# A change to a kernel

A Trainium2 kernel in Tile for eight cores. Each change is traced through the code before it is run; then its result is given, and at the end why.

## The reference

~~~python
import math
import jax, jax.numpy as jnp
from jax import lax
import numpy as np
D_MODEL = 1024
BATCH = 1
SEQ = 1024
DEPTH = 1
N_ATTN_HEADS = 4
ATTN_HEAD_DIM = 64
ATTN_V_DIM = 2 * ATTN_HEAD_DIM
ATTN_QK_WIDTH = N_ATTN_HEADS * 2 * ATTN_HEAD_DIM
ATTN_WIDTH = N_ATTN_HEADS * ATTN_V_DIM
ROPE_THETA = 10000.0
Q_BLOCK = 128
CONV_WIDTH = 512
CONV_SIZE = 3
PEER_HEADS = 8
PEER_N_KEYS = 128
PEER_N_EXPERTS = PEER_N_KEYS * PEER_N_KEYS
PEER_HALF_DIM = 128
PEER_TOPK = 16
TOKEN_CHUNK = 128
NORM_EPS = 1e-6
IN_SIZES = (ATTN_QK_WIDTH, ATTN_QK_WIDTH, ATTN_WIDTH, CONV_WIDTH, CONV_WIDTH, CONV_WIDTH, D_MODEL, D_MODEL)
IN_WIDTH = 2 * ATTN_QK_WIDTH + ATTN_WIDTH + 3 * CONV_WIDTH + 2 * D_MODEL
kernel_name = "hybrid_diffattn_shortconv_peer_block"
def rmsnorm(x, w):
    xf = x.astype(jnp.float32)
    y = xf * lax.rsqrt(jnp.mean(xf * xf, axis=-1, keepdims=True) + NORM_EPS)
    return (y * w.astype(jnp.float32)).astype(x.dtype)
def rope_tables(seq, dim):
    inv_freq = 1.0 / (ROPE_THETA ** (jnp.arange(0, dim, 2, dtype=jnp.float32) / dim))
    ang = jnp.arange(seq, dtype=jnp.float32)[:, None] * inv_freq[None, :]
    ang = jnp.concatenate([ang, ang], axis=-1)
    return jnp.cos(ang), jnp.sin(ang)
def apply_rope(t, cos, sin):
    half = t.shape[-1] // 2
    t1, t2 = t[..., :half], t[..., half:]
    rot = jnp.concatenate([-t2, t1], axis=-1)
    c = cos[None, :, None, None, :].astype(t.dtype)
    s = sin[None, :, None, None, :].astype(t.dtype)
    return t * c + rot * s
def diff_attention(q, k, v, lam):
    b, s, h, _, dh = q.shape
    scale = 1.0 / math.sqrt(dh)
    nb = s // Q_BLOCK
    qb = jnp.moveaxis(q.reshape(b, nb, Q_BLOCK, h, 2, dh), 1, 0)
    def block(qblk):
        sc = jnp.einsum('bqhmd,bkhmd->bhmqk', qblk, k).astype(jnp.float32) * scale
        p = jax.nn.softmax(sc, axis=-1)
        diff = p[:, :, 0] - lam * p[:, :, 1]
        return jnp.einsum('bhqk,bkhe->bqhe', diff.astype(v.dtype), v)
    out = lax.map(block, qb)
    return jnp.moveaxis(out, 0, 1).reshape(b, s, h, v.shape[-1])
def short_conv(z, conv_w):
    c = z.shape[-1]
    return lax.conv_general_dilated(
        z, conv_w.reshape(CONV_SIZE, 1, c).astype(z.dtype), window_strides=(1,),
        padding=((CONV_SIZE // 2, CONV_SIZE // 2),),
        dimension_numbers=('NWC', 'WIO', 'NWC'), feature_group_count=c)
def mixer_block(xn, w_in, lq1, lk1, lq2, lk2, subln_w, conv_w, w_pa, w_pb, w_o, cos, sin, lambda_init):
    b, s, _ = xn.shape
    proj = xn @ w_in
    offs, acc = [], 0
    for sz in IN_SIZES[:-1]:
        acc += sz
        offs.append(acc)
    q, k, v, bg, cg, xc, ga, gb = jnp.split(proj, offs, axis=-1)
    q = apply_rope(q.reshape(b, s, N_ATTN_HEADS, 2, ATTN_HEAD_DIM), cos, sin)
    k = apply_rope(k.reshape(b, s, N_ATTN_HEADS, 2, ATTN_HEAD_DIM), cos, sin)
    v = v.reshape(b, s, N_ATTN_HEADS, ATTN_V_DIM)
    lam = (jnp.exp(jnp.sum(lq1.astype(jnp.float32) * lk1.astype(jnp.float32)))
           - jnp.exp(jnp.sum(lq2.astype(jnp.float32) * lk2.astype(jnp.float32))) + lambda_init)
    attn = diff_attention(q, k, v, lam)
    attn = rmsnorm(attn, subln_w) * (1.0 - lambda_init)
    y_attn = attn.reshape(b, s, ATTN_WIDTH) @ w_pa
    y_conv = (bg * short_conv(cg * xc, conv_w)) @ w_pb
    merged = jax.nn.sigmoid(ga) * y_attn + jax.nn.sigmoid(gb) * y_conv
    return merged @ w_o
def peer_ffn(hn, w_query, sub_keys, expert_u, expert_v):
    b, s, d = hn.shape
    chunks = hn.reshape(-1, TOKEN_CHUNK, d)
    def chunk(xc):
        c = xc.shape[0]
        q = (xc @ w_query).reshape(c, PEER_HEADS, 2, PEER_HALF_DIM)
        sc = jnp.einsum('chpd,hpnd->chpn', q, sub_keys).astype(jnp.float32)
        s1, i1 = lax.top_k(sc[:, :, 0], PEER_TOPK)
        s2, i2 = lax.top_k(sc[:, :, 1], PEER_TOPK)
        cand = (s1[..., :, None] + s2[..., None, :]).reshape(c, PEER_HEADS, PEER_TOPK * PEER_TOPK)
        cidx = (i1[..., :, None] * PEER_N_KEYS + i2[..., None, :]).reshape(c, PEER_HEADS, PEER_TOPK * PEER_TOPK)
        top, pos = lax.top_k(cand, PEER_TOPK)
        eidx = jnp.take_along_axis(cidx, pos, axis=-1)
        g = jax.nn.softmax(top, axis=-1)
        u = expert_u[eidx]
        a = jax.nn.gelu(jnp.einsum('chkd,cd->chk', u, xc), approximate=False)
        vv = expert_v[eidx]
        return jnp.einsum('chk,chkd->cd', (g.astype(a.dtype) * a), vv)
    out = lax.map(chunk, chunks)
    return out.reshape(b, s, d)
def setup_float32(seed: int = 0) -> dict:
    key = jax.random.key(0)
    ks = jax.random.split(key, 20)
    f32 = jnp.float32
    n = lambda k, shape, sc: jax.random.normal(k, shape, f32) * sc
    return {
        "x": n(ks[0], (BATCH, SEQ, D_MODEL), 1.0),
        "attn_norm_w": 1.0 + n(ks[1], (DEPTH, D_MODEL), 0.01),
        "w_in": n(ks[2], (DEPTH, D_MODEL, IN_WIDTH), D_MODEL ** -0.5),
        "lambda_q1": n(ks[3], (DEPTH, ATTN_HEAD_DIM), 0.1),
        "lambda_k1": n(ks[4], (DEPTH, ATTN_HEAD_DIM), 0.1),
        "lambda_q2": n(ks[5], (DEPTH, ATTN_HEAD_DIM), 0.1),
        "lambda_k2": n(ks[6], (DEPTH, ATTN_HEAD_DIM), 0.1),
        "subln_w": 1.0 + n(ks[7], (DEPTH, ATTN_V_DIM), 0.01),
        "conv_w": n(ks[8], (DEPTH, CONV_SIZE, CONV_WIDTH), CONV_SIZE ** -0.5),
        "w_proj_attn": n(ks[9], (DEPTH, ATTN_WIDTH, D_MODEL), ATTN_WIDTH ** -0.5),
        "w_proj_conv": n(ks[10], (DEPTH, CONV_WIDTH, D_MODEL), CONV_WIDTH ** -0.5),
        "w_out": n(ks[11], (DEPTH, D_MODEL, D_MODEL), D_MODEL ** -0.5),
        "ffn_norm_w": 1.0 + n(ks[12], (DEPTH, D_MODEL), 0.01),
        "w_query": n(ks[13], (DEPTH, D_MODEL, PEER_HEADS * 2 * PEER_HALF_DIM), D_MODEL ** -0.5),
        "sub_keys": n(ks[14], (DEPTH, PEER_HEADS, 2, PEER_N_KEYS, PEER_HALF_DIM), PEER_HALF_DIM ** -0.5),
        "expert_u": n(ks[15], (DEPTH, PEER_N_EXPERTS, D_MODEL), D_MODEL ** -0.5),
        "expert_v": n(ks[16], (DEPTH, PEER_N_EXPERTS, D_MODEL), PEER_HEADS ** -0.5),
        "final_norm_w": 1.0 + n(ks[17], (D_MODEL,), 0.01),
    }
def reference_float32(x, attn_norm_w, w_in, lambda_q1, lambda_k1, lambda_q2, lambda_k2, subln_w, conv_w,
              w_proj_attn, w_proj_conv, w_out, ffn_norm_w, w_query, sub_keys, expert_u, expert_v,
              final_norm_w):
    cos, sin = rope_tables(x.shape[1], ATTN_HEAD_DIM)
    h = x
    for l in range(DEPTH):
        lambda_init = 0.8 - 0.6 * math.exp(-0.3 * l)
        xn = rmsnorm(h, attn_norm_w[l])
        h = h + mixer_block(xn, w_in[l], lambda_q1[l], lambda_k1[l], lambda_q2[l], lambda_k2[l],
                            subln_w[l], conv_w[l], w_proj_attn[l], w_proj_conv[l], w_out[l],
                            cos, sin, lambda_init)
        hn = rmsnorm(h, ffn_norm_w[l])
        h = h + peer_ffn(hn, w_query[l], sub_keys[l], expert_u[l], expert_v[l])
    return rmsnorm(h, final_norm_w)
_drawn_inputs = setup_float32
def setup_float32(seed=0):
    import zlib
    import numpy as np
    out = dict(_drawn_inputs(seed))
    spreads = {}
    factors = {'attn_norm_w': 2.833,
     'lambda_q1': 12.741,
     'lambda_q2': 64.0,
     'subln_w': 40.488,
     'ffn_norm_w': 28.192,
     'final_norm_w': 33.034,
     'lambda_k1': 3.14}
    for name, (base, spread) in spreads.items():
        noise = np.random.default_rng([zlib.crc32(name.encode()), seed]).standard_normal(out[name].shape)
        drawn = base * np.exp(spread * noise) if base else spread * noise
        out[name] = __import__('jax').numpy.asarray(drawn.astype(out[name].dtype))
    for name, factor in factors.items():
        out[name] = (out[name] * factor).astype(out[name].dtype)
    return out
def setup_inputs():
    return {k: jnp.asarray(v).astype(jnp.bfloat16) for k, v in setup_float32(0).items()}
def reference(**inputs):
    out = reference_float32(**{k: v.astype(jnp.float32) for k, v in inputs.items()})
    return jax.tree.map(lambda v: v.astype(jnp.bfloat16), out)
~~~

## The kernel

This version passes the check below.

~~~python
import numpy as np
import concourse.bass as bass
from concourse import mybir
BF = mybir.dt.bfloat16
F16 = mybir.dt.float16
F32 = mybir.dt.float32
FR = mybir.dt.float32r
U32 = mybir.dt.uint32
ALU = mybir.AluOpType
ACTF = mybir.ActivationFunctionType
AX = mybir.AxisListType
GRP = [list(range(8))]
CORES = ("core_a", "core_b", "hbm")
def input_shard_spec():
    return {"expert_u": (None, CORES, None), "expert_v": (None, CORES, None)}
def _tables():
    inv = 1.0 / (10000.0 ** (np.arange(0, 64, 2, dtype=np.float32) / np.float32(64)))
    ang = np.arange(1024, dtype=np.float32)[:, None] * inv[None, :].astype(np.float32)
    ang = np.concatenate([ang, ang], axis=-1).astype(np.float32)
    c, s = np.cos(ang).T, np.sin(ang).T
    c2 = np.concatenate([c * 0.125, c], 0).astype(np.float32)
    s2 = np.concatenate([s * 0.125, s], 0).astype(np.float32)
    sign = np.where((np.arange(128) % 64) < 32, -1.0, 1.0).astype(np.float32)
    s2 = s2 * sign[:, None]
    perm = np.zeros((128, 128), np.float32)
    for p in range(128):
        perm[p ^ 32, p] = 1.0
    ident = np.eye(128, dtype=np.float32)
    iota16 = np.repeat(np.arange(128, dtype=np.float32)[:, None], 16, 1).reshape(-1)
    iotar = np.repeat(np.arange(16, dtype=np.float32), 128)
    sel = np.zeros((128, 240), np.float32)
    for p in range(128):
        sel[p, 112 + p % 16] = 1.0
    return c2, s2, perm, ident, iota16, iotar, sel
def kernel(tc, ins, outs):
    nc = tc.nc
    c2, s2, perm_np, ident_np, iota16_np, iotar_np, sel_np = _tables()
    out = outs[0]
    d_c = nc.inline_tensor(c2.astype(np.float16), name="tabc")
    d_s = nc.inline_tensor(s2.astype(np.float16), name="tabs")
    d_perm = nc.inline_tensor(perm_np, name="tabperm")
    d_id = nc.inline_tensor(ident_np, name="tabid")
    d_small = nc.inline_tensor(np.broadcast_to(np.concatenate([iota16_np, iotar_np])[None], (128, 4096)).copy(), name="tabiota")
    d_sel = nc.inline_tensor(sel_np, name="tabsel")
    pid = nc.sync.partition_id()
    pida = nc.scalar.partition_id()
    persist = tc.alloc_tile_pool(name="persist", bufs=1, side="left")
    uT = persist.tile([128, 8, 2048], BF, name="uT")
    keysT = persist.tile([128, 16, 128], BF, name="keysT")
    hnTs = persist.tile([128, 8, 128], F16, name="hnTs")
    h_sb = persist.tile([128, 1024], F32, name="h_sb")
    x_own = persist.tile([128, 1024], BF, name="x_own")
    idf = persist.tile([128, 128], F32, name="idf")
    idh = persist.tile([128, 128], F16, name="idh")
    sel = persist.tile([128, 240], BF, name="sel")
    fwr = persist.tile([128, 1024], BF, name="fwr")
    fnr = persist.tile([128, 1024], BF, name="fnr")
    eps = persist.tile([128, 1], F32, name="eps")
    small = persist.tile([128, 64], F32, name="small")
    lamt = persist.tile([128, 4, 64], BF, name="lamt")
    subw = persist.tile([128, 1], BF, name="subw")
    nc.vector.memset(eps[:], 1e-6)
    mhalf = persist.tile([128, 1], F32, name="mhalf")
    nc.vector.memset(mhalf[:], -0.5)
    post = tc.alloc_tile_pool(name="post", bufs=1, side="left")
    wts = tc.alloc_tile_pool(name="wts", bufs=1, side="left")
    wpa = wts.tile([128, 4, 1024], BF, name="wpa")
    wpb = wts.tile([128, 4, 1024], BF, name="wpb")
    wout = wts.tile([128, 8, 1024], BF, name="wout")
    inp = tc.alloc_tile_pool(name="inp", bufs=1, side="left")
    attn = tc.alloc_tile_pool(name="attn", bufs=1, side="right")
    ps = tc.alloc_tile_pool(name="ps1", bufs=1, space=bass.MemoryType.PSUM)
    def pst(nm, tag, shape=(128, 512), dt=F32):
        return ps.tile(list(shape), dt, name=nm, tag=tag, bufs={"s": 3, "pj": 2, "st": 2, "mr": 1}[tag])
    def HS(hf):
        return slice(hf * 512, (hf + 1) * 512)
    xT = inp.tile([128, 8, 1024], BF, name="xT")
    w16 = inp.tile([128, 8, 768], F16, name="w16")
    wb = w16[:].bitcast(BF)
    anw = inp.tile([128, 8], BF, name="anw")
    ropec = inp.tile([128, 1024], F16, name="ropec")
    ropes = inp.tile([128, 1024], F16, name="ropes")
    permr = inp.tile([128, 128], FR, name="permr")
    ones = inp.tile([128, 128], BF, name="ones")
    cwb = attn.tile([128, 3], BF, name="cwb")
    x0 = ins["x"][0]
    wv = ins["w_in"][0].rearrange("(k p) c -> p k c", p=128)
    def wload(eng, off, base, n, idx):
        eng.dma_start(out=wb[:, :, off:off + n], in_=wv[:, :, bass.ds(base + idx * n, n)])
    with tc.manual_schedule(engines={mybir.EngineType.SP, mybir.EngineType.Activation}):
        with nc.allow_non_contiguous_dma(reason="small"):
            nc.scalar.dma_start(out=anw[:], in_=ins["attn_norm_w"][0].rearrange("(k p) -> p k", p=128))
        wload(nc.scalar, 0, 0, 64, pida)
        wload(nc.scalar, 64, 512, 64, pida)
        nc.scalar.dma_start(out=permr[:].bitcast(F32), in_=d_perm[:, :])
        for k in range(8):
            nc.sync.dma_start_transpose(out=xT[:, k, :], in_=x0[:, k * 128:(k + 1) * 128])
        wload(nc.sync, 128, 1024, 128, pid // 2)
        nc.sync.dma_start(out=ropec[:], in_=d_c[:, :])
        nc.sync.dma_start(out=ropes[:], in_=d_s[:, :])
        nc.sync.dma_start(out=idf[:], in_=d_id[:, :])
        wload(nc.sync, 256, 1536, 64, pid)
        wload(nc.sync, 320, 2048, 64, pid)
        wload(nc.sync, 448, 2560, 64, pid)
        with nc.allow_non_contiguous_dma(reason="small"):
            nc.sync.dma_start(out=cwb[64:128, :], in_=ins["conv_w"][0].rearrange("j c -> c j")[bass.ds(pid * 64, 64), :])
        wload(nc.sync, 512, 3072, 128, pid)
        wload(nc.sync, 640, 4096, 128, pid)
        for k in range(8):
            nc.sync.dma_start_transpose(out=uT[:, k, :], in_=ins["expert_u"][0][:, k * 128:(k + 1) * 128])
        nc.sync.dma_start_transpose(out=keysT[:].rearrange("p a b -> p (a b)"),
                                    in_=ins["sub_keys"][0].rearrange("h q n d -> (h q n) d"))
        for i, nm in enumerate(["lambda_q1", "lambda_k1", "lambda_q2", "lambda_k2"]):
            nc.sync.dma_start(out=lamt[:, i, :], in_=ins[nm][0:1, :].to_broadcast([128, 64]))
        with nc.allow_non_contiguous_dma(reason="small"):
            nc.sync.dma_start(out=subw[:], in_=ins["subln_w"][0].rearrange("(p o) -> p o", o=1))
        nc.sync.dma_start(out=wpa[:], in_=ins["w_proj_attn"][0].rearrange("(k p) n -> p k n", p=128))
        for R in range(8):
            nc.sync.dma_start(out=wpb[16 * R:16 * R + 16], in_=ins["w_proj_conv"][0][64 * R:64 * R + 64, :].rearrange("(c i) n -> i c n", i=16))
        nc.sync.dma_start(out=x_own[:], in_=x0[bass.ds(pid * 128, 128), :])
        nc.sync.dma_start(out=wout[:], in_=ins["w_out"][0].rearrange("(k p) n -> p k n", p=128))
        nc.sync.dma_start(out=fwr[:], in_=ins["ffn_norm_w"][0:1, :].to_broadcast([128, 1024]))
        nc.sync.dma_start(out=fnr[:], in_=ins["final_norm_w"].rearrange("(o n) -> o n", o=1).to_broadcast([128, 1024]))
    nc.vector.memset(ones[:], 1.0 / 1024)
    nc.gpsimd.memset(w16[:, :, 384:448], 0.0)
    def wscale(eng, a, b):
        eng.tensor_tensor(out=w16[:, :, a:b], in0=wb[:, :, a:b], in1=anw[:].unsqueeze(2).to_broadcast([128, 8, b - a]), op=ALU.mult)
    PT = attn.tile([128, 8, 1024], F16, name="PT")
    PTb = PT[:].bitcast(BF)
    ssp = [pst("ssp", "pj") for _ in range(2)]
    qkp = [pst("qkp", "s") for _ in range(2)]
    wscale(nc.vector, 0, 128)
    for k in range(8):
        xsq = PTb[:, k, :]
        if k in (1, 3, 5):
            nc.scalar.activation(xsq, xT[:, k, :], ACTF.Square)
        else:
            nc.vector.tensor_tensor(out=xsq, in0=xT[:, k, :], in1=xT[:, k, :], op=ALU.mult)
        for hf in range(2):
            nc.tensor.matmul(ssp[hf][:], lhsT=ones[:], rhs=PTb[:, k, HS(hf)], start=(k == 0), stop=(k == 7))
        for hf in range(2):
            nc.tensor.matmul(qkp[hf][:], lhsT=w16[:, k, 0:128], rhs=xT[:, k, HS(hf)], start=(k == 0), stop=(k == 7))
    Rb = attn.tile([128, 1024], F32, name="Rb")
    def t1(nm, dt=F32):
        return attn.tile([128, 1024], dt, name=nm, tag="t1", bufs=4)
    sse = t1("sse")
    tq = t1("tq", FR)
    uq = t1("uq")
    wq_ = t1("wq_")
    qT = attn.tile([128, 1024], FR, name="qT")
    kT = attn.tile([128, 1024], FR, name="kT")
    Rm = attn.tile([128, 1024], F32, name="Rm")
    o128 = attn.tile([128, 1], F32, name="o128")
    rc = attn.tile([128, 8], F32, name="rc")
    vaug = attn.tile([128, 8, 130], F16, name="vaug")
    nc.gpsimd.memset(kT[64:65, :].bitcast(F32), -1.0)
    nc.gpsimd.memset(vaug[:, :, 128:130], 1.0)
    nc.gpsimd.memset(o128[:], 1.0 / 128)
    with tc.manual_schedule(engines={mybir.EngineType.PE, mybir.EngineType.DVE, mybir.EngineType.Pool}):
        wscale(nc.vector, 128, 256)
        for hf in range(2):
            nc.scalar.activation(sse[:, HS(hf)], ssp[hf][:], ACTF.Ln, bias=eps[:], scale=1.0)
        for hf in range(2):
            nc.scalar.activation(Rb[:, HS(hf)], sse[:, HS(hf)], ACTF.Exp, scale=-0.5)
        vps = [pst("vp", "s"), pst("vp", "mr")]
        for hf in range(2):
            for i in range(4):
                for k in range(8):
                    nc.tensor.matmul(vps[hf][:, i * 128:(i + 1) * 128], lhsT=xT[:, k, hf * 512 + i * 128:hf * 512 + (i + 1) * 128], rhs=w16[:, k, 128:256],
                                     start=(k == 0), stop=(k == 7))
        wscale(nc.vector, 256, 384)
        nc.vector.tensor_copy(idh[:], idf[:])
        rots = []
        for hf in range(2):
            nc.vector.tensor_tensor(out=tq[:, HS(hf)], in0=qkp[hf][:], in1=Rb[:, HS(hf)], op=ALU.mult)
            rot = pst("rot", "st")
            nc.tensor.matmul(rot[:], lhsT=permr[:], rhs=tq[:, HS(hf)], start=True, stop=True)
            nc.gpsimd.tensor_tensor(out=uq[:, HS(hf)], in0=tq[:, HS(hf)].bitcast(F32), in1=ropec[:, HS(hf)], op=ALU.mult)
            rots.append(rot)
        rcp = pst("rcp", "s")
        for i in range(8):
            nc.tensor.matmul(rcp[:, i:i + 1], lhsT=Rb[:, i * 128:(i + 1) * 128], rhs=o128[:], start=True, stop=True)
        nc.scalar.copy(rc[:], rcp[:, 0:8])
        for hf in range(2):
            nc.vector.tensor_tensor(out=wq_[:, HS(hf)], in0=rots[hf][:], in1=ropes[:, HS(hf)], op=ALU.mult)
            nc.vector.tensor_tensor(out=kT[0:64, HS(hf)], in0=uq[64:128, HS(hf)], in1=wq_[64:128, HS(hf)], op=ALU.add)
            nc.vector.tensor_tensor(out=qT[0:64, HS(hf)], in0=uq[0:64, HS(hf)], in1=wq_[0:64, HS(hf)], op=ALU.add)
        wscale(nc.gpsimd, 448, 512)
        nc.gpsimd.tensor_copy(Rm[0:64, :], Rb[0:64, :])
        nc.gpsimd.tensor_tensor(out=Rm[64:128, :], in0=Rb[64:128, :], in1=Rb[64:128, :], op=ALU.mult)
        wscale(nc.gpsimd, 512, 640)
        wscale(nc.gpsimd, 640, 768)
    for hf in range(2):
        for i in range(4):
            nc.scalar.activation(vaug[:, hf * 4 + i, 0:128], vps[hf][:, i * 128:(i + 1) * 128], ACTF.Copy, scale=rc[:, hf * 4 + i:hf * 4 + i + 1])
    mz = attn.tile([128, 8, 65], BF, name="mz")
    nc.gpsimd.memset(mz[:], 0.0)
    m2 = attn.tile([128, 8, 2], F32, name="m2")
    o_sb = attn.tile([128, 8, 128], F16, name="o_sb")
    def rowmax(hf):
        bs = slice(4 * hf, 4 * hf + 4)
        for i in range(4 * hf, 4 * hf + 4):
            for kh in range(2):
                sp = pst("sp", "s")
                nc.tensor.matmul(sp[:], lhsT=qT[0:64, i * 128:(i + 1) * 128], rhs=kT[0:64, HS(kh)], start=True, stop=True)
                nc.vector.reduce_max(m2[:, i, kh:kh + 1], sp[:], axis=AX.X)
        nc.vector.tensor_tensor(out=mz[:, bs, 64:65], in0=m2[:, bs, 0:1], in1=m2[:, bs, 1:2], op=ALU.max)
        mrow = pst("mrow", "mr")
        for i in range(4 * hf, 4 * hf + 4):
            nc.tensor.matmul(mrow[0:65, (i % 4) * 128:(i % 4 + 1) * 128], lhsT=mz[:, i, :], rhs=idh[:], start=True, stop=True)
        nc.scalar.copy(qT[64:65, HS(hf)], mrow[64:65, :])
    def expst(hf):
        for j in range(8):
            stp = pst("stp", "st")
            nc.tensor.matmul(stp[:], lhsT=kT[0:65, j * 128:(j + 1) * 128], rhs=qT[0:65, HS(hf)], start=True, stop=True)
            nc.scalar.activation(PT[:, j, HS(hf)], stp[:], ACTF.Exp)
    def pv(hf):
        for i in range(4 * hf, 4 * hf + 4):
            op_ = pst("op_", "s")
            for j in range(8):
                nc.tensor.matmul(op_[:, 0:129], lhsT=PT[:, j, i * 128:(i + 1) * 128], rhs=vaug[:, j, 0:129], start=(j == 0), stop=(j == 7))
            ri = attn.tile([128, 1], F32, name="ri", bufs=2)
            nc.vector.reciprocal(ri[:], op_[:, 128:129])
            nc.vector.tensor_scalar(out=o_sb[:, i, :], in0=op_[:, 0:128], scalar1=ri[:], scalar2=None, op0=ALU.mult)
    def proj(a, b, hf):
        p = pst("pj", "pj")
        for k in range(8):
            nc.tensor.matmul(p[:], lhsT=w16[:, k, a:b], rhs=xT[:, k, HS(hf)], start=(k == 0), stop=(k == 7))
        return p
    O = post.tile([128, 8, 128], F16, name="O")
    cvr = post.tile([128, 4, 128], F16, name="cvr")
    thr = post.tile([128, 2, 8, 128], F16, name="thr")
    bps = [proj(256, 384, hf) for hf in range(2)]
    rowmax(0)
    bc = t1("bc")
    z = attn.tile([128, 1028], FR, name="z")
    nc.gpsimd.memset(z[:, 0:1].bitcast(F32), 0.0)
    nc.gpsimd.memset(z[:, 1025:1028].bitcast(F32), 0.0)
    nc.gpsimd.memset(z[0:64, 1:1025].bitcast(F32), 0.0)
    dg = attn.tile([128, 3, 128], FR, name="dg")
    nc.gpsimd.memset(dg[:].bitcast(F32), 0.0)
    cwf = attn.tile([128, 3], F32, name="cwf")
    nc.gpsimd.tensor_copy(cwf[64:128, :], cwb[64:128, :])
    for j in range(3):
        nc.gpsimd.tensor_scalar(out=dg[64:128, j, 0:64], in0=idf[64:128, 64:128], scalar1=cwf[64:128, j:j + 1], scalar2=None, op0=ALU.mult)
    for hf in range(2):
        nc.vector.tensor_tensor(out=bc[:, HS(hf)], in0=bps[hf][:], in1=Rm[:, HS(hf)], op=ALU.mult)
        p = proj(384, 512, hf)
        nc.vector.tensor_tensor(out=z[64:128, 1 + hf * 512:513 + hf * 512], in0=p[64:128, :], in1=bc[64:128, HS(hf)], op=ALU.mult)
    rowmax(1)
    expst(0)
    pv(0)
    expst(1)
    pv(1)
    with tc.collective(replica_groups=GRP, shared_outs=[O[:]], sems=1, stream="o") as cc:
        n0 = cc.remote_dma_broadcast_einops(O[:], o_sb[:], remote_sem=cc.sems[0], rearrange="R p S e -> S p R e")
        cc.wait_inc(cc.sems[0], n0, acquire=[O[:]])
    lp = post.tile([128, 2, 64], F32, name="lp")
    nc.gpsimd.tensor_tensor(out=lp[:], in0=lamt[:, 0::2, :], in1=lamt[:, 1::2, :], op=ALU.mult)
    nc.vector.reduce_sum(small[:, 0:2], lp[:], axis=AX.X)
    nc.scalar.activation(small[:, 2:4], small[:, 0:2], ACTF.Exp)
    nc.vector.tensor_tensor(out=small[:, 4:5], in0=small[:, 3:4], in1=small[:, 2:3], op=ALU.subtract)
    nc.vector.tensor_scalar(out=small[:, 5:6], in0=small[:, 4:5], scalar1=-0.2, scalar2=None, op0=ALU.add)
    subs = post.tile([128, 1], F32, name="subs")
    nc.vector.tensor_scalar(out=subs[:], in0=subw[:], scalar1=0.8, scalar2=None, op0=ALU.mult)
    th = attn.tile([128, 2, 1024], F16, name="th")
    cv = attn.tile([64, 1024], F16, name="cv")
    tg = [t1("tg") for g in range(2)]
    def gate(g, hf):
        p = proj(512 + 128 * g, 640 + 128 * g, hf)
        nc.vector.tensor_tensor(out=tg[g][:, HS(hf)], in0=p[:], in1=Rb[:, HS(hf)], op=ALU.mult)
        nc.scalar.activation(th[:, g, HS(hf)], tg[g][:, HS(hf)], ACTF.Tanh, scale=0.5)
    def gsend_th(g):
        with tc.collective(replica_groups=GRP, shared_outs=[thr[:, g]], sems=1, stream="g") as cc:
            n0 = cc.remote_dma_broadcast_einops(thr[:, g], th[:, g, :].rearrange("p (s t) -> p s t", s=8), remote_sem=cc.sems[0], rearrange="R p S t -> S p R t")
            cc.wait_inc(cc.sems[0], n0, acquire=[thr[:, g]])
    with tc.manual_schedule(engines={mybir.EngineType.PE, mybir.EngineType.DVE, mybir.EngineType.Activation}):
        gate(1, 0)
        gate(1, 1)
        gsend_th(1)
        for hf in range(2):
            cvp = pst("cvp", "pj")
            for j in range(3):
                nc.tensor.matmul(cvp[:], lhsT=dg[:, j, :], rhs=z[:, hf * 512 + j:hf * 512 + j + 512], start=(j == 0), stop=(j == 2))
            nc.vector.scalar_tensor_tensor(out=cv[:, HS(hf)], in0=cvp[0:64, :], scalar=1.0 / 16, in1=bc[0:64, HS(hf)], op0=ALU.mult, op1=ALU.mult)
        with tc.collective(replica_groups=GRP, shared_outs=[cvr[:]], sems=1, stream="g") as cc:
            n0 = cc.remote_dma_broadcast_einops(cvr[:], cv[:].rearrange("p (s t) -> p s t", s=8), remote_sem=cc.sems[0], rearrange="R (c i) S t -> S (R i) c t", sizes={"c": 4})
            cc.wait_inc(cc.sems[0], n0, acquire=[cvr[:]])
        gate(0, 0)
        dif = post.tile([128, 4, 128], F32, name="dif")
        nc.vector.scalar_tensor_tensor(out=dif[:], in0=O[:, 1::2, :], scalar=small[:, 5:6], in1=O[:, 0::2, :], op0=ALU.mult, op1=ALU.add)
        dsq = post.tile([128, 4, 128], F32, name="dsq", tag="mh", bufs=2)
        nc.vector.scalar_tensor_tensor(out=dsq[:], in0=dif[:], scalar=1.0 / 128, in1=dif[:], op0=ALU.mult, op1=ALU.mult)
        nc.vector.reduce_sum(small[:, 8:12], dsq[:], axis=AX.X)
        nc.vector.tensor_scalar(out=small[:, 12:16], in0=small[:, 8:12], scalar1=1e-6, scalar2=None, op0=ALU.add)
        gate(0, 1)
        nc.gpsimd.tensor_tensor(out=small[:, 16:20], in0=small[:, 12:16], in1=mhalf[:].to_broadcast([128, 4]), op=ALU.pow)
        gsend_th(0)
        at16 = post.tile([128, 4, 128], F16, name="at16")
        nc.vector.tensor_tensor(out=at16[:], in0=dif[:], in1=small[:, 16:20].unsqueeze(2).to_broadcast([128, 4, 128]), op=ALU.mult)
        atp = pst("atp", "st", (128, 4, 128), F16)
        for k in range(4):
            nc.tensor.transpose(atp[:, k, :], at16[:, k, :], idh[:])
        atT = post.tile([128, 4, 128], F16, name="atT")
        nc.vector.tensor_scalar(out=atT[:], in0=atp[:], scalar1=subs[:], scalar2=None, op0=ALU.mult)
        yb = post.tile([128, 1024], F32, name="yb")
        yaps = []
        for hf in range(2):
            yap = pst("yap", "s")
            for r in range(4):
                for k in range(4):
                    nc.tensor.matmul(yap[:, r * 128:(r + 1) * 128], lhsT=wpa[:, k, hf * 512 + r * 128:hf * 512 + (r + 1) * 128], rhs=atT[:, k, :], start=(k == 0), stop=(k == 3))
            yaps.append(yap)
        for hf in range(2):
            ycp = pst("ycp", "pj")
            for r in range(4):
                for k in range(4):
                    nc.tensor.matmul(ycp[:, r * 128:(r + 1) * 128], lhsT=wpb[:, k, hf * 512 + r * 128:hf * 512 + (r + 1) * 128], rhs=cvr[:, k, :], start=(k == 0), stop=(k == 3))
            nc.vector.scalar_tensor_tensor(out=yb[:, HS(hf)], in0=thr[:, 1].rearrange("p r t -> p (r t)")[:, HS(hf)], scalar=1.0, in1=ycp[:], op0=ALU.add, op1=ALU.mult)
        mg = post.tile([128, 8, 128], F16, name="mg")
        for hf in range(2):
            sl = HS(hf)
            mgt = post.tile([128, 512], F32, name="mgt", tag="mh", bufs=2)
            nc.vector.scalar_tensor_tensor(out=mgt[:], in0=thr[:, 0].rearrange("p r t -> p (r t)")[:, sl], scalar=1.0, in1=yaps[hf][:], op0=ALU.add, op1=ALU.mult)
            nc.vector.scalar_tensor_tensor(out=mg[:, hf * 4:hf * 4 + 4, :].rearrange("p r t -> p (r t)"), in0=mgt[:], scalar=1.0 / 16, in1=yb[:, sl], op0=ALU.mult, op1=ALU.add)
        junk = post.tile([128, 512], BF, name="junk")
        hps = [pst("hp", "st"), pst("hp", "st")]
        for rh in range(2):
            for hf in range(2):
                for r in range(4 * rh, 4 * rh + 4):
                    nc.tensor.matmul(hps[hf][:], lhsT=mg[:, r, :], rhs=wout[:, r, HS(hf)], start=(r == 0), stop=(r == 7))
        for hf in range(2):
            nc.vector.scalar_tensor_tensor(out=h_sb[:, HS(hf)], in0=hps[hf][:], scalar=8.0, in1=x_own[:, HS(hf)], op0=ALU.mult, op1=ALU.add)
            nc.scalar.activation(junk[:], h_sb[:, HS(hf)], ACTF.Square, scale=1.0 / 32, accum_out=small[:, 20 + hf:21 + hf])
        nc.vector.tensor_scalar(out=small[:, 23:24], in0=small[:, 20:21], scalar1=small[:, 21:22], scalar2=1e-6, op0=ALU.add, op1=ALU.add)
        nc.gpsimd.tensor_tensor(out=small[:, 22:23], in0=small[:, 23:24], in1=mhalf[:], op=ALU.pow)
        hn16 = post.tile([128, 1024], F16, name="hn16")
        for hf in range(2):
            nc.vector.scalar_tensor_tensor(out=hn16[:, HS(hf)], in0=h_sb[:, HS(hf)], scalar=small[:, 22:23], in1=fwr[:, HS(hf)], op0=ALU.mult, op1=ALU.mult)
            hnp = pst("hnp", "s", (128, 4, 128), F16)
            for k in range(4):
                nc.tensor.transpose(hnp[:, k, :], hn16[:, (hf * 4 + k) * 128:(hf * 4 + k + 1) * 128], idh[:])
            nc.scalar.copy(hnTs[:, hf * 4:hf * 4 + 4, :], hnp[:])
    inp.release()
    wts.release()
    post.release()
    attn.release()
    ps.release()
    wvp = tc.alloc_tile_pool(name="wvp", bufs=1, side="right", reuse_waits="tile")
    wqs = wvp.tile([128, 8, 2048], BF, name="wqs", tag="wv")
    hnT = wvp.tile([128, 8, 8, 128], F16, name="hnT", tag="hnT")
    with tc.collective(replica_groups=GRP, shared_outs=[hnT[:]], sems=1) as cc:
        n0 = cc.remote_dma_broadcast_einops(hnT[:], hnTs[:], remote_sem=cc.sems[0], repeat="R p k t -> S p R k t")
        cc.wait_inc(cc.sems[0], n0, acquire=[hnT[:]])
    for q4 in range(4):
        nc.sync.dma_start(out=wqs[:, :, q4 * 512:(q4 + 1) * 512], in_=ins["w_query"][0].rearrange("(k p) n -> p k n", p=128)[:, :, q4 * 512:(q4 + 1) * 512])
    ffn = tc.alloc_tile_pool(name="ffn", bufs=1, side="left", reuse_waits="tile")
    iota16 = ffn.tile([128, 128, 16], BF, name="iota16")
    iotar = ffn.tile([128, 16, 16, 8], BF, name="iotar")
    nc.gpsimd.dma_start(out=iota16[:].rearrange("p a b -> p (a b)"), in_=d_small[:, 0:2048])
    nc.gpsimd.dma_start(out=iotar[:].rearrange("p a b c -> p (a b c)"), in_=d_small[:, 2048:4096])
    nc.gpsimd.dma_start(out=sel[:], in_=d_sel[:, :])
    A = ffn.tile([128, 16, 1024], BF, name="A")
    psU = tc.alloc_tile_pool(name="psU", bufs=1, space=bass.MemoryType.PSUM, reuse_waits="tile")
    psS = tc.alloc_tile_pool(name="psS", bufs=1, space=bass.MemoryType.PSUM, reuse_waits="tile")
    gat = tc.alloc_tile_pool(name="gat", bufs=1, side="left", reuse_waits="tile")
    qTp = gat.tile([128, 16, 128], F16, name="qTp")
    sps = psS.tile([128, 16, 128], F32, name="sps")
    for q4 in range(4):
        qp = psU.tile([128, 512], F32, name="qp", tag="o%d" % (q4 % 2), bufs=2)
        for m in range(4):
            hpi = q4 * 4 + m
            for k in range(8):
                nc.tensor.matmul(qp[:, m * 128:(m + 1) * 128], lhsT=wqs[:, k, hpi * 128:(hpi + 1) * 128], rhs=hnTs[:, k, :], start=(k == 0), stop=(k == 7))
        nc.scalar.copy(qTp[:, q4 * 4:q4 * 4 + 4, :].rearrange("p a b -> p (a b)"), qp[:, 0:512])
        for m in range(4):
            hpi = q4 * 4 + m
            nc.tensor.matmul(sps[:, hpi, :], lhsT=qTp[:, hpi, :], rhs=keysT[:, hpi, :], start=True, stop=True)
    V = wvp.tile([128, 16, 1024], BF, name="V", tag="wv")
    for a4 in range(4):
        nc.sync.dma_start(out=V[:, a4 * 4:a4 * 4 + 4, :], in_=ins["expert_v"][0].rearrange("(a p) n -> p a n", p=128)[:, a4 * 4:a4 * 4 + 4, :])
    s1 = gat.tile([128, 16, 128], F32, name="s1")
    vv = gat.tile([128, 16, 16], F32, name="vv")
    ix = gat.tile([128, 16, 16], U32, name="ix")
    for q4 in range(4):
        hs = range(q4 * 4, q4 * 4 + 4)
        for i in hs:
            nc.vector.max(out=vv[:, i, 0:8], in_=sps[:, i, :])
        for i in hs:
            nc.vector.match_replace(out=s1[:, i, :], in_to_replace=vv[:, i, 0:8], in_values=sps[:, i, :], imm_value=-3.0e38)
        for i in hs:
            nc.vector.max_index(out=ix[:, i, 0:8], in_max=vv[:, i, 0:8], in_values=sps[:, i, :])
        for i in hs:
            nc.vector.max(out=vv[:, i, 8:16], in_=s1[:, i, :])
        for i in hs:
            nc.vector.max_index(out=ix[:, i, 8:16], in_max=vv[:, i, 8:16], in_values=s1[:, i, :])
    cand = gat.tile([128, 8, 16, 16], F32, name="cand")
    nc.vector.tensor_tensor(out=cand[:], in0=vv[:, 0::2, :].unsqueeze(3).to_broadcast([128, 8, 16, 16]),
                            in1=vv[:, 1::2, :].unsqueeze(2).to_broadcast([128, 8, 16, 16]), op=ALU.add)
    candf = cand[:].rearrange("p h a b -> p h (a b)")
    cand2 = gat.tile([128, 8, 256], F32, name="cand2")
    top = gat.tile([128, 8, 16], F32, name="top")
    pos = gat.tile([128, 8, 16], U32, name="pos")
    for h4 in range(2):
        hs = range(h4 * 4, h4 * 4 + 4)
        for h in hs:
            nc.vector.max(out=top[:, h, 0:8], in_=candf[:, h, :])
        for h in hs:
            nc.vector.match_replace(out=cand2[:, h, :], in_to_replace=top[:, h, 0:8], in_values=candf[:, h, :], imm_value=-3.0e38)
        for h in hs:
            nc.vector.max_index(out=pos[:, h, 0:8], in_max=top[:, h, 0:8], in_values=candf[:, h, :])
        for h in hs:
            nc.vector.max(out=top[:, h, 8:16], in_=cand2[:, h, :])
        for h in hs:
            nc.vector.max_index(out=pos[:, h, 8:16], in_max=top[:, h, 8:16], in_values=cand2[:, h, :])
    ex = gat.tile([128, 8, 16], F32, name="ex")
    nc.vector.tensor_tensor(out=ex[:], in0=top[:], in1=top[:, :, 0:1].to_broadcast([128, 8, 16]), op=ALU.subtract)
    ex2 = gat.tile([128, 8, 16], F32, name="ex2")
    nc.scalar.activation(ex2[:], ex[:], ACTF.Exp)
    gs = gat.tile([128, 16], F32, name="gs")
    nc.vector.reduce_sum(gs[:, 0:8], ex2[:], axis=AX.X)
    nc.vector.reciprocal(gs[:, 8:16], gs[:, 0:8])
    ent = gat.tile([128, 3, 16, 8], F32, name="ent")
    nc.vector.tensor_tensor(out=ent[:, 2].rearrange("p k h -> p h k"), in0=ex2[:], in1=gs[:, 8:16].unsqueeze(2).to_broadcast([128, 8, 16]), op=ALU.mult)
    rr = gat.tile([128, 2, 8, 16], U32, name="rr")
    nc.vector.tensor_scalar(out=rr[:, 0], in0=pos[:], scalar1=4, scalar2=None, op0=ALU.logical_shift_right)
    nc.vector.tensor_scalar(out=rr[:, 1], in0=pos[:], scalar1=15, scalar2=None, op0=ALU.bitwise_and)
    rf = gat.tile([128, 2, 16, 8], BF, name="rf")
    ixf = gat.tile([128, 2, 16, 8], BF, name="ixf")
    for w in range(2):
        nc.vector.tensor_copy(rf[:, w].rearrange("p k h -> p h k"), rr[:, w])
        nc.vector.tensor_copy(ixf[:, w].rearrange("p r h -> p h r"), ix[:, w::2, :])
    for w in range(2):
        eq = gat.tile([128, 16, 128], BF, name="eq", bufs=2)
        nc.vector.tensor_tensor(out=eq[:], in0=rf[:, w].rearrange("p k h -> p (k h)").unsqueeze(1).to_broadcast([128, 16, 128]),
                                in1=iotar[:].rearrange("p r k h -> p r (k h)"), op=ALU.is_equal)
        nc.vector.tensor_tensor(out=eq[:].rearrange("p r (k h) -> p r k h", h=8), in0=eq[:].rearrange("p r (k h) -> p r k h", h=8),
                                in1=ixf[:, w].unsqueeze(2).to_broadcast([128, 16, 16, 8]), op=ALU.mult)
        for n in (8, 4, 2):
            nc.vector.tensor_tensor(out=eq[:, 0:n, :], in0=eq[:, 0:n, :], in1=eq[:, n:2 * n, :], op=ALU.add)
        nc.vector.tensor_tensor(out=ent[:, w].rearrange("p k h -> p (k h)"), in0=eq[:, 0, :], in1=eq[:, 1, :], op=ALU.add)
    entT = ffn.tile([128, 3, 128], BF, name="entT")
    psS.release()
    psG = tc.alloc_tile_pool(name="psG", bufs=1, space=bass.MemoryType.PSUM, reuse_waits="tile")
    ep = psG.tile([128, 512], F32, name="ep", tag="g", bufs=4)
    for w in range(3):
        nc.tensor.transpose(ep[:, w * 128:(w + 1) * 128], ent[:, w].rearrange("p k h -> p (k h)"), idf[:])
    nc.vector.tensor_copy(entT[:].rearrange("p a b -> p (a b)"), ep[:, 0:384])
    gat.release()
    gp_ = tc.alloc_tile_pool(name="gp", bufs=1, side="left", reuse_waits="tile")
    Grs = []
    oas, obs, Gss = {}, {}, {}
    def onehot(j):
        ts = slice(16 * j, 16 * j + 16)
        oa = gp_.tile([128, 128, 16], BF, name="oa", bufs=2)
        ob = gp_.tile([128, 128, 16], BF, name="ob", bufs=2)
        for w, o in ((0, oa), (1, ob)):
            nc.vector.tensor_tensor(out=o[:], in0=iota16[:], in1=entT[:, w, ts].unsqueeze(1).to_broadcast([128, 128, 16]), op=ALU.is_equal)
        nc.vector.tensor_tensor(out=oa[:], in0=oa[:], in1=entT[:, 2, ts].unsqueeze(1).to_broadcast([128, 128, 16]), op=ALU.mult)
        oas[j], obs[j] = oa, ob
    def gmm(j, b):
        if b == 0:
            Gss[j] = gp_.tile([128, 8, 16, 16], BF, name="Gs", bufs=2)
        gpp = psG.tile([128, 4, 128], F32, name="gpp", tag="g", bufs=4)
        for t in range(4):
            nc.tensor.matmul(gpp[:, t, :], lhsT=obs[j][:, :, 4 * b + t], rhs=oas[j][:, :, 4 * b + t], start=True, stop=True)
        nc.scalar.copy(Gss[j][:, :, :, 4 * b:4 * b + 4], gpp[:].rearrange("p t (s a) -> p s a t", s=8))
    def gsend(j):
        Gs = Gss[j]
        Gr = gp_.tile([128, 8, 16, 16], BF, name="Gr", bufs=5)
        with tc.collective(replica_groups=GRP, shared_outs=[Gr[:]], sems=1, stream="g") as cc:
            n0 = cc.remote_dma_broadcast_einops(Gr[:].rearrange("p r a t -> p r (a t)"), Gs[:].rearrange("p s a t -> p s (a t)"),
                                                remote_sem=cc.sems[0], rearrange="R p S f -> S p R f")
            cc.wait_inc(cc.sems[0], n0, acquire=[Gr[:]])
        Grs.append(Gr)
    def ublock(a):
        ups = [psU.tile([128, 512], F32, name="up", tag="o%d" % hf, bufs=2) for hf in range(2)]
        for hf in range(2):
            for k in range(8):
                nc.tensor.matmul(ups[hf][:], lhsT=uT[:, k, a * 128:(a + 1) * 128], rhs=hnT[:, hf * 4:hf * 4 + 4, k, :],
                                 start=(k == 0), stop=(k == 7))
            nc.scalar.activation(A[:, a, hf * 512:(hf + 1) * 512], ups[hf][:], ACTF.Gelu)
    Av = A[:].rearrange("p a (r t) -> p a r t", r=8)
    Ws = {}
    ops = {}
    def wmul(j):
        W = gp_.tile([128, 16, 8, 16], BF, name="W", bufs=2)
        for hf in range(4):
            asl = slice(hf * 4, hf * 4 + 4)
            nc.vector.tensor_tensor(out=W[:, asl], in0=Av[:, asl, :, 16 * j:16 * j + 16], in1=Grs[j][:].rearrange("p r a t -> p a r t")[:, asl], op=ALU.mult)
        Ws[j] = W
    def vmm(j, alo, ahi, hfs=(0, 1)):
        if j not in ops:
            ops[j] = [psU.tile([128, 512], F32, name="op2", tag="o%d" % hf, bufs=2) for hf in range(2)]
        for a in range(alo, ahi):
            for hf in hfs:
                nc.tensor.matmul(ops[j][hf][:], lhsT=Ws[j][:, a].rearrange("p r t -> p (r t)"), rhs=V[:, a, hf * 512:(hf + 1) * 512],
                                 start=(a == 0), stop=(a == 15))
    y_sb = gp_.tile([128, 1024], BF, name="y_sb")
    def reduce_(j, pt, c0, c1):
        ysl = y_sb[16 * j:16 * j + 16, c0:c1]
        with tc.collective(replica_groups=GRP, shared_outs=[ysl], shared_ins=[pt[:]], sems=1, stream="p") as cc:
            n0 = cc.remote_dma_broadcast_einops(ysl, pt[:], remote_sem=cc.sems[0], reduce="R (S i) n -> S i n", op=ALU.add)
            cc.wait_inc(cc.sems[0], n0, acquire=[ysl], acquire_for_writing=[pt[:]])
    def evac(j):
        pt = gp_.tile([128, 1024], BF, name="pt", bufs=2)
        nc.scalar.copy(pt[:, 0:512], ops[j][0][:])
        nc.vector.tensor_copy(pt[:, 512:1024], ops[j][1][:])
        reduce_(j, pt, 0, 1024)
    def evac_half(j, hf):
        pt = gp_.tile([128, 512], BF, name="pth", bufs=2)
        nc.scalar.copy(pt[:, 0:256], ops[j][hf][:, 0:256])
        nc.vector.tensor_copy(pt[:, 256:512], ops[j][hf][:, 256:512])
        reduce_(j, pt, 512 * hf, 512 * hf + 512)
    fa = wvp.tile([128, 8, 1024], BF, name="fa", tag="hnT")
    h2 = gp_.tile([128, 1024], F32, name="h2")
    jk = gp_.tile([128, 1024], BF, name="jk")
    fo = gp_.tile([128, 1024], BF, name="fo")
    outv = out[0].rearrange("(r p) n -> p r n", p=128)
    def final(lo, hi, send, halves=1):
        q = slice(lo, hi)
        w = 1024 // halves
        for c in range(halves):
            cs = slice(c * w, c * w + w)
            nc.vector.tensor_tensor(out=h2[q, cs], in0=y_sb[q, cs], in1=h_sb[q, cs], op=ALU.add)
            nc.scalar.activation(jk[q, cs], h2[q, cs], ACTF.Square, scale=1.0 / 32, accum_out=small[q, 28 + c:29 + c])
        if halves == 2:
            nc.vector.tensor_scalar(out=small[q, 31:32], in0=small[q, 28:29], scalar1=small[q, 29:30], scalar2=1e-6, op0=ALU.add, op1=ALU.add)
        else:
            nc.vector.tensor_scalar(out=small[q, 31:32], in0=small[q, 28:29], scalar1=1e-6, scalar2=None, op0=ALU.add)
        nc.gpsimd.tensor_tensor(out=small[q, 32:33], in0=small[q, 31:32], in1=mhalf[q], op=ALU.pow)
        nc.vector.scalar_tensor_tensor(out=fo[q], in0=h2[q], scalar=small[q, 32:33], in1=fnr[q], op0=ALU.mult, op1=ALU.mult)
        p = slice(send, hi)
        with tc.collective(replica_groups=GRP, shared_outs=[fa[p]], sems=1, stream="f") as cc:
            n0 = cc.remote_dma_broadcast_einops(fa[p], fo[p], remote_sem=cc.sems[0], repeat="R p n -> S p R n")
            cc.wait_inc(cc.sems[0], n0, acquire=[fa[p]])
        nc.sync.dma_start(out=outv[p], in_=fa[p])
    for a in range(16):
        ublock(a)
        if a in (9, 11, 13):
            onehot((a - 9) // 2)
            for b in range(4):
                gmm((a - 9) // 2, b)
            gsend((a - 9) // 2)
    onehot(3)
    for b in range(4):
        gmm(3, b)
    gsend(3)
    onehot(4)
    with tc.manual_schedule(engines={mybir.EngineType.PE, mybir.EngineType.DVE, mybir.EngineType.Activation}):
        wmul(0)
        for j in range(8):
            if j >= 1:
                evac(j - 1)
            if j + 1 < 8:
                wmul(j + 1)
            if j < 7:
                for b in range(4):
                    vmm(j, 4 * b, 4 * b + 4)
                    if j + 4 < 8:
                        gmm(j + 4, b)
            else:
                vmm(j, 0, 16, (0,))
                vmm(j, 0, 16, (1,))
            if j + 4 < 8:
                gsend(j + 4)
            if j + 5 < 8:
                onehot(j + 5)
            if j in (3, 5, 7):
                i = (j - 3) // 2
                final(32 * i, 32 * i + 32, 32 * i)
        evac_half(7, 0)
        final(96, 112, 96)
        evac_half(7, 1)
        final(96, 128, 112, 2)
    gp_.release()
    ffn.release()
    persist.release()
    wvp.release()
    psG.release()
    psU.release()
~~~

## The check

Each version is built for the chip and then run in the instruction-level simulator with its race detector on. The run must end, and the outputs must be finite and agree with the reference within bounds. A version can fail by a data race, a semaphore race, a deadlock, NaN or inf, wrong values, a read of memory that it has not written, or a refusal by the build. The simulator fills memory that was never written with NaN and refuses most reads of bytes that still belong to an earlier tile. Tile gives a tile its slot at its first write; tiles of one tag take their slots in the order in which the code first writes them, while other ready work may be reordered; a deadlock over slots is found when the kernel is built.

## Change 1, to the kernel above

~~~diff
--- before.py
+++ after.py
@@ -129,17 +129,30 @@
     PTb = PT[:].bitcast(BF)
     ssp = [pst("ssp", "pj") for _ in range(2)]
     qkp = [pst("qkp", "s") for _ in range(2)]
+    warm = pst("warm", "mr")
+    wrm = attn.tile([128, 512], BF, name="wrm")
+    nc.vector.memset(wrm[:], 0.0)
+    for i in range(14):
+        nc.tensor.matmul(warm[:], lhsT=ones[:], rhs=wrm[:], start=True, stop=True)
+    def sq(k):
+        if k in (1, 3, 5):
+            nc.scalar.activation(PTb[:, k, :], xT[:, k, :], ACTF.Square)
+        else:
+            nc.vector.tensor_tensor(out=PTb[:, k, :], in0=xT[:, k, :], in1=xT[:, k, :], op=ALU.mult)
+    def ssmm(k, first, last):
+        for hf in range(2):
+            nc.tensor.matmul(ssp[hf][:], lhsT=ones[:], rhs=PTb[:, k, HS(hf)], start=first, stop=last)
+    def qkmm(k):
+        for hf in range(2):
+            nc.tensor.matmul(qkp[hf][:], lhsT=w16[:, k, 0:128], rhs=xT[:, k, HS(hf)], start=(k == 0), stop=(k == 7))
     wscale(nc.vector, 0, 128)
     for k in range(8):
-        xsq = PTb[:, k, :]
+        sq(k)
         if k in (1, 3, 5):
-            nc.scalar.activation(xsq, xT[:, k, :], ACTF.Square)
-        else:
-            nc.vector.tensor_tensor(out=xsq, in0=xT[:, k, :], in1=xT[:, k, :], op=ALU.mult)
-        for hf in range(2):
-            nc.tensor.matmul(ssp[hf][:], lhsT=ones[:], rhs=PTb[:, k, HS(hf)], start=(k == 0), stop=(k == 7))
-        for hf in range(2):
-            nc.tensor.matmul(qkp[hf][:], lhsT=w16[:, k, 0:128], rhs=xT[:, k, HS(hf)], start=(k == 0), stop=(k == 7))
+            nc.vector.tensor_tensor(out=PTb[:, k, :], in0=PTb[:, k - 1, :], in1=PTb[:, k, :], op=ALU.add)
+        if k in (1, 3, 5, 6, 7):
+            ssmm(k, k == 1, k == 7)
+        qkmm(k)
     Rb = attn.tile([128, 1024], F32, name="Rb")
     def t1(nm, dt=F32):
         return attn.tile([128, 1024], dt, name=nm, tag="t1", bufs=4)
@@ -162,12 +175,15 @@
             nc.scalar.activation(sse[:, HS(hf)], ssp[hf][:], ACTF.Ln, bias=eps[:], scale=1.0)
         for hf in range(2):
             nc.scalar.activation(Rb[:, HS(hf)], sse[:, HS(hf)], ACTF.Exp, scale=-0.5)
+        nc.scalar.activation(Rm[0:64, :], sse[0:64, :], ACTF.Exp, scale=-0.5)
+        nc.scalar.activation(Rm[64:128, :], sse[64:128, :], ACTF.Exp, scale=-1.0)
         vps = [pst("vp", "s"), pst("vp", "mr")]
         for hf in range(2):
             for i in range(4):
                 for k in range(8):
                     nc.tensor.matmul(vps[hf][:, i * 128:(i + 1) * 128], lhsT=xT[:, k, hf * 512 + i * 128:hf * 512 + (i + 1) * 128], rhs=w16[:, k, 128:256],
                                      start=(k == 0), stop=(k == 7))
+        wscale(nc.gpsimd, 448, 512)
         wscale(nc.vector, 256, 384)
         nc.vector.tensor_copy(idh[:], idf[:])
         rots = []
@@ -185,9 +201,6 @@
             nc.vector.tensor_tensor(out=wq_[:, HS(hf)], in0=rots[hf][:], in1=ropes[:, HS(hf)], op=ALU.mult)
             nc.vector.tensor_tensor(out=kT[0:64, HS(hf)], in0=uq[64:128, HS(hf)], in1=wq_[64:128, HS(hf)], op=ALU.add)
             nc.vector.tensor_tensor(out=qT[0:64, HS(hf)], in0=uq[0:64, HS(hf)], in1=wq_[0:64, HS(hf)], op=ALU.add)
-        wscale(nc.gpsimd, 448, 512)
-        nc.gpsimd.tensor_copy(Rm[0:64, :], Rb[0:64, :])
-        nc.gpsimd.tensor_tensor(out=Rm[64:128, :], in0=Rb[64:128, :], in1=Rb[64:128, :], op=ALU.mult)
         wscale(nc.gpsimd, 512, 640)
         wscale(nc.gpsimd, 640, 768)
     for hf in range(2):
@@ -231,8 +244,10 @@
     cvr = post.tile([128, 4, 128], F16, name="cvr")
     thr = post.tile([128, 2, 8, 128], F16, name="thr")
     bps = [proj(256, 384, hf) for hf in range(2)]
+    bc = t1("bc")
+    for hf in range(2):
+        nc.vector.tensor_tensor(out=bc[:, HS(hf)], in0=bps[hf][:], in1=Rm[:, HS(hf)], op=ALU.mult)
     rowmax(0)
-    bc = t1("bc")
     z = attn.tile([128, 1028], FR, name="z")
     nc.gpsimd.memset(z[:, 0:1].bitcast(F32), 0.0)
     nc.gpsimd.memset(z[:, 1025:1028].bitcast(F32), 0.0)
@@ -244,7 +259,6 @@
     for j in range(3):
         nc.gpsimd.tensor_scalar(out=dg[64:128, j, 0:64], in0=idf[64:128, 64:128], scalar1=cwf[64:128, j:j + 1], scalar2=None, op0=ALU.mult)
     for hf in range(2):
-        nc.vector.tensor_tensor(out=bc[:, HS(hf)], in0=bps[hf][:], in1=Rm[:, HS(hf)], op=ALU.mult)
         p = proj(384, 512, hf)
         nc.vector.tensor_tensor(out=z[64:128, 1 + hf * 512:513 + hf * 512], in0=p[64:128, :], in1=bc[64:128, HS(hf)], op=ALU.mult)
     rowmax(1)
@@ -295,7 +309,16 @@
         nc.vector.tensor_scalar(out=small[:, 12:16], in0=small[:, 8:12], scalar1=1e-6, scalar2=None, op0=ALU.add)
         gate(0, 1)
         nc.gpsimd.tensor_tensor(out=small[:, 16:20], in0=small[:, 12:16], in1=mhalf[:].to_broadcast([128, 4]), op=ALU.pow)
+        ycps = []
+        for hf in range(2):
+            ycp = pst("ycp", "s")
+            for r in range(4):
+                for k in range(4):
+                    nc.tensor.matmul(ycp[:, r * 128:(r + 1) * 128], lhsT=wpb[:, k, hf * 512 + r * 128:hf * 512 + (r + 1) * 128], rhs=cvr[:, k, :], start=(k == 0), stop=(k == 3))
+            ycps.append(ycp)
         gsend_th(0)
+        yb = post.tile([128, 1024], F32, name="yb")
+        yaps = []
         at16 = post.tile([128, 4, 128], F16, name="at16")
         nc.vector.tensor_tensor(out=at16[:], in0=dif[:], in1=small[:, 16:20].unsqueeze(2).to_broadcast([128, 4, 128]), op=ALU.mult)
         atp = pst("atp", "st", (128, 4, 128), F16)
@@ -303,20 +326,14 @@
             nc.tensor.transpose(atp[:, k, :], at16[:, k, :], idh[:])
         atT = post.tile([128, 4, 128], F16, name="atT")
         nc.vector.tensor_scalar(out=atT[:], in0=atp[:], scalar1=subs[:], scalar2=None, op0=ALU.mult)
-        yb = post.tile([128, 1024], F32, name="yb")
-        yaps = []
-        for hf in range(2):
-            yap = pst("yap", "s")
+        for hf in range(2):
+            nc.vector.scalar_tensor_tensor(out=yb[:, HS(hf)], in0=thr[:, 1].rearrange("p r t -> p (r t)")[:, HS(hf)], scalar=1.0, in1=ycps[hf][:], op0=ALU.add, op1=ALU.mult)
+        for hf in range(2):
+            yap = pst("yap", "pj")
             for r in range(4):
                 for k in range(4):
                     nc.tensor.matmul(yap[:, r * 128:(r + 1) * 128], lhsT=wpa[:, k, hf * 512 + r * 128:hf * 512 + (r + 1) * 128], rhs=atT[:, k, :], start=(k == 0), stop=(k == 3))
             yaps.append(yap)
-        for hf in range(2):
-            ycp = pst("ycp", "pj")
-            for r in range(4):
-                for k in range(4):
-                    nc.tensor.matmul(ycp[:, r * 128:(r + 1) * 128], lhsT=wpb[:, k, hf * 512 + r * 128:hf * 512 + (r + 1) * 128], rhs=cvr[:, k, :], start=(k == 0), stop=(k == 3))
-            nc.vector.scalar_tensor_tensor(out=yb[:, HS(hf)], in0=thr[:, 1].rearrange("p r t -> p (r t)")[:, HS(hf)], scalar=1.0, in1=ycp[:], op0=ALU.add, op1=ALU.mult)
         mg = post.tile([128, 8, 128], F16, name="mg")
         for hf in range(2):
             sl = HS(hf)
@@ -509,8 +526,7 @@
         reduce_(j, pt, 0, 1024)
     def evac_half(j, hf):
         pt = gp_.tile([128, 512], BF, name="pth", bufs=2)
-        nc.scalar.copy(pt[:, 0:256], ops[j][hf][:, 0:256])
-        nc.vector.tensor_copy(pt[:, 256:512], ops[j][hf][:, 256:512])
+        nc.scalar.copy(pt[:], ops[j][hf][:])
         reduce_(j, pt, 512 * hf, 512 * hf + 512)
     fa = wvp.tile([128, 8, 1024], BF, name="fa", tag="hnT")
     h2 = gp_.tile([128, 1024], F32, name="h2")
@@ -570,8 +586,8 @@
                 i = (j - 3) // 2
                 final(32 * i, 32 * i + 32, 32 * i)
         evac_half(7, 0)
+        evac_half(7, 1)
         final(96, 112, 96)
-        evac_half(7, 1)
         final(96, 128, 112, 2)
     gp_.release()
     ffn.release()
~~~

### Trace

1. The hunks, in order.
   - Hunk 1: adds `warm` (PSUM tag "mr"), `wrm` (1024 bytes per partition in `attn`) and 14 matmuls. The squares are summed in pairs in `PTb`, so `ssp` gets five matmuls per half.
   - Hunk 2: two ScalarE activations write `Rm` from `sse`. `wscale(nc.gpsimd, 448, 512)` moves earlier.
   - Hunk 3: the old Pool writes of `Rm` go.
   - Hunks 4 and 5: the `bc` writes move before `rowmax(0)`.
   - Hunks 6 and 7: `ycp` moves from tag "pj" to "s" and runs before `gsend_th(0)`; `yap` moves from "s" to "pj"; `yb` comes before `mgt`.
   - Hunk 8: `evac_half` becomes one ScalarE copy of 512 columns.
   - Hunk 9: `evac_half(7, 1)` goes before `final(96, 112, 96)`.

2. Does `warm` read anything unwritten or hold its bank? `nc.vector.memset(ones[:], 1.0 / 1024)` and `nc.vector.memset(wrm[:], 0.0)` write both operands. Each matmul is BF by BF into 512 fp32 columns, exactly 2 KiB, with `start=True`. Nothing reads the result. Tag "mr" has one slot: `warm`, then the second `vp`, then `mrow`. The next writer of the slot is again TensorE, and `warm` has no reader to wait for. The bank count stays at 3+2+2+1 = 8.

3. Does `wrm` still fit? Usable space is 224 − 16 KiB, about 208 KiB; the total has to be added up.
   - `persist`: 32768+4096+2048+4096+2048+512+256+480+2048+2048+32+256+512+32+32 = 51264.
   - `post`: 2048+1024+4096+512+32+2048+4096+1024+1024+4096+2048+1024+2048 = 25120.
   - `wts`: 8192+8192+16384 = 32768.
   - `inp`: 16384+12288+32+2048+2048+512+256 = 33568.
   - `attn`: `cwb` 32, `PT` 16384, `Rb` 4096, "t1" 16384, `qT`, `kT` and `Rm` 12288, `o128` and `rc` 64, `vaug` 2080, `mz` 1056, `m2` 64, `o_sb` 2048, `ri` 64, `z` 4128, `dg` 1536, `cwf` 32, `th` 4096, `cv` 2048, `wrm` 1024. This gives 67424.
   
   The sum is 210144, which leaves about 2,700 bytes. It fits, though narrowly. The later phase gains no tile.

4. Is the sum of squares complete? At k=0, `sq(0)` only. At k=1, slot 1 becomes x0²+x1² and `ssmm(1, True, False)` opens both `ssp` banks. At k=3 slot 3 holds x2²+x3², and at k=5 slot 5 holds x4²+x5². At k=6 plane 6 alone is added, and at k=7 plane 7 with `last=True`. Every plane counts once, and the one clearing flag is on the first matmul of each bank. `qkmm(k)` uses other banks and keeps `start=(k == 0)`.
   
   The add has `out` equal to `in1`, the very same addresses, so each element is read before its own write; the overlap hazard the Trainium skill gives under "VectorE: DVE Perf Modes" is for shifted ranges in two-port modes, and `tensor_tensor` has none. For k = 1, 3, 5 the plane comes from ScalarE and the add runs on VectorE; the tracked RAW dependency through `PT` orders them. One bf16 rounding of a pair sum disappears in a mean over 1024 terms.

5. Is `Rm` right, and written before use? `sse` = ln(ms+eps). Rows 0:64 get exp(−0.5·sse) = `Rb`; rows 64:128 get exp(−sse) = `Rb`². These are the old values. Both activations come after both `Ln` halves and write all 1024 columns. The reader `in1=Rm[:, HS(hf)]` follows. Start partitions 0 and 64 match between input and output.

6. Does the longer life of `sse` close a cycle in tag "t1"? First writes run `sse`, `tq`, `uq`, `wq_`, `bc`, then two `tg`. `bc` takes the slot of `sse` after `Rb` and `Rm` have been computed from it. Those activations depend on `ssp` only, never on `bc`, so the chain runs one way.

7. Pool order is now `wscale` 448:512, `uq` half 0, `uq` half 1, `wscale` 512:640, 640:768. Could the early scale wait on something behind it? It reads `wb` columns 448:512 and `anw`, both loaded by DMA, and no DMA waits on Pool. Columns 384:448 are zeroed by the earlier memset. `proj(384, 512, hf)` reads both afterwards. No wait points backward.

8. Does `bc` before `rowmax(0)` alter the "pj" tag? The order is `ssp` twice, `bps` twice, then the two `proj(384, 512)` tiles. Each of the latter needs a `bps` slot, freed by the `bc` multiply of its half, which is now written earlier. That is easier than before. `bc` has one PSUM input.

9. In the second manual block, can PE, VectorE and ScalarE block one another? PE runs gate(1,0), gate(1,1), `cvp` twice, gate(0,0), gate(0,1), `ycp` twice, the `atp` transposes, then `yap` twice. VectorE runs `tg` twice, `cv` twice, `tg`, `dif` through `small[:, 12:16]`, `tg`, `at16`, `atT`, `yb` twice, `mgt`/`mg`. ScalarE runs the four tanh instructions in gate order.
   - `ycp` waits on `cvr`, whose send needs `cv` on each core. VectorE writes both `cv` halves ahead of `at16`, so nothing there waits for `ycp`.
   - `atT` waits for `atp`, which sits behind `ycp` on PE; `ycp` waits for nothing later on VectorE.
   - `gsend_th(0)` comes after the `ycp` code, but what it sends is tanh(0,·), issued earlier.
   
   The in-order chain has no loop on one core or across cores.

10. The slots. Tag "s": `ycp` 0 and 1 take slots of past `op_` tiles, freed by `o_sb` writes; `hnp` 0 takes the third and `hnp` 1 the slot of `ycp` 0, freed by `yb`, which precedes `hn16` on VectorE. Tag "pj": `yap` 0 and 1 take the slots of gate(0,0) and gate(0,1), whose readers are the two `tg` multiplies, ahead of `atT`. `yb` now reads `ycps[hf]` and `thr[:, 1]`: one PSUM input. `mgt` reads `yaps[hf]`, still live. No wait closes on itself.
   
    Is `cvr` readable at the earlier place? `cc.wait_inc(cc.sems[0], n0, acquire=[cvr[:]])` comes before the `ycp` code, and `wpb` was loaded by DMA. The four r-groups in a bank run one after another, each finished before the next `start`, in disjoint columns.

11. `evac_half`: the copy is 512 fp32 PSUM columns into a `[128, 512]` BF tile, full cover, legal on ScalarE. "pth" has two slots for two tiles, so no reuse. ScalarE's order becomes copy 0, copy 1, then Square of `final(96, 112)`. Copy 1 needs the last `vmm`, which PE issues with no dependence on `final`.

12. Can `final(96, 112, 96)` touch bytes of the later reduce? It reads `y_sb[96:112]`, written by j=6; the two reduces write `y_sb[112:128]`, columns 0:512 and 512:1024, disjoint. `final(96, 128, 112, 2)` comes after both waits. It rewrites `fo[96:112]`, which the first `final` sends; that is a write after a read through a tracked tile. Two "p" reduces now come back to back, each with its own `cc.sems` declaration and own `pt`; `evac(6)` and `evac_half(7, 0)` were already written without a `final` between them. How a stream places its semaphores is not printed, so nothing further can be claimed there.

13. Weighing: no certain fault was found. The riskiest new access is the early PE read of `cvr`, closed by the `wait_inc` with `acquire=[cvr[:]]`, followed by the back-to-back reduces on stream "p" and the margin of about 2,700 bytes. The arithmetic matches the old one up to a small rounding. The forecast is a pass, with the remaining doubt on the collectives' unseen ordering.

Verdict before the run: it passes the check (chance of passing: 86 in 100).

### Result

The version passed the check.

## Why change 1 passed

A near version gave wrong values:

~~~text
AssertionError: relative error 1.248995e+00 > 2e-2
assert 1.2489949753601421 < 0.02
~~~

From that version to this one:

~~~diff
--- before.py
+++ after.py
@@ -146,8 +146,7 @@
         for hf in range(2):
             nc.tensor.matmul(qkp[hf][:], lhsT=w16[:, k, 0:128], rhs=xT[:, k, HS(hf)], start=(k == 0), stop=(k == 7))
+    wscale(nc.vector, 0, 128)
     for k in range(8):
         sq(k)
-        if k == 2:
-            wscale(nc.vector, 0, 128)
         if k in (1, 3, 5):
             nc.vector.tensor_tensor(out=PTb[:, k, :], in0=PTb[:, k - 1, :], in1=PTb[:, k, :], op=ALU.add)
~~~

The break that the near version shows is the order of `wscale(nc.vector, 0, 128)` against `qkmm(k)`. `w16` is an F16 tile whose bytes first hold raw bf16 weights, loaded through `wb`. One `wscale` turns columns 0:128 of all eight planes into scaled F16 values, in place. In this version it stands before the loop, so every `qkmm(k)` is written after it and Tile's dependency tracking makes the matmuls wait.

The near version ran it inside the loop at `if k == 2:`. There `qkmm(0)` and `qkmm(1)` come earlier in program order, so the tracker sees reads followed by a write: `wscale` waits for them. Planes 0 and 1 are then multiplied as bf16 bits read as F16. A weight of 0.03125 has the bits 0x3D00, which F16 reads as 1.25, and the `attn_norm_w` factor is missing too. The q and k projections are wrong, though finite. The bytes were written by DMA and the accesses are ordered, so no unwritten read or race arises.

The message, `relative error 1.248995e+00 > 2e-2`, names no instruction; the moved line is the only difference. The deciding rule comes from the code's program order, which Tile turns into dependencies. The original kernel also had the line before its loop. No chip run is shown: not run.

The trace in hindsight. The forecast was right. No step decided on the real risk: step 4 passes `qkmm(k)` with "uses other banks and keeps `start=(k == 0)`" and never asks when columns 0:128 are scaled.

Step 12 is false at "`evac(6)` and `evac_half(7, 0)` were already written without a `final` between them": at j = 7 `final(64, 96, 64)` stands between. Back-to-back pairs without one do exist, for example `evac(5)` and `evac(6)`, or `evac(3)` and `evac(4)`.

Step 7 is false as worded, "no DMA waits on Pool": the `outv[p]` store depends on the Pool `pow` through `fo` and `fa`.

Recounted, step 3's 210144 bytes and about 2,700 spare hold. Step 12's doubt on the semaphores of stream "p" rested on unprinted placement; the pass settles it for the simulator only.

To carry over. When a loop around an in-place weight conversion is rewritten, check that the conversion stands in program order before the first matmul that reads any of the columns it converts, in any plane; dependency tracking preserves the written order, even when that order is wrong.
